# A change to a kernel

A Trainium2 kernel in raw Bass. Each change is traced through the code before it is run; then its result is given, and at the end why.

## The inputs

From the reference program:

~~~python
D_MODEL = 1024
BATCH = 1
SEQ = 512
DEPTH = 2
CHUNK = 64
HEAD_DIM = 64
A_HEADS = 8
A_LEFT_CHUNKS = 8
A_BAND = (A_LEFT_CHUNKS + 1) * CHUNK
REL_CLIP = 128
A_WIDTH = A_HEADS * HEAD_DIM
B_HEADS = 8
B_KV_HEADS = 2
B_WINDOW = 128
B_LEFT_CHUNKS = B_WINDOW // CHUNK - 1
B_BAND = (B_LEFT_CHUNKS + 1) * CHUNK
B_WIDTH = B_HEADS * HEAD_DIM
B_KV_WIDTH = B_KV_HEADS * HEAD_DIM
N_BRANCHES = 2
IN_COLS = 3 * A_WIDTH + B_WIDTH + 2 * B_KV_WIDTH + N_BRANCHES * D_MODEL
D_FF = 2816
N_EXPERTS = 8
TOP_K = 2
D_FF_EXPERT = 1408
N_DENSE = (DEPTH + 1) // 2
N_MOE = DEPTH // 2
EPS = 1e-6
NEG_INF = -1e30
kernel_name = "hybrid_chunk_relpos_swa_sink_moe"
_drawn_inputs = setup_inputs
def setup_inputs(seed: int = 0) -> dict:
    key = jax.random.key(seed)
    ks = jax.random.split(key, 20)
    def nrm(k, shape, scale):
        return jax.random.normal(k, shape, jnp.float32) * scale
    return {
        "x": nrm(ks[0], (BATCH, SEQ, D_MODEL), 1.0),
        "norm_mix": 1.0 + nrm(ks[1], (DEPTH, D_MODEL), 0.05),
        "w_in": nrm(ks[2], (DEPTH, D_MODEL, IN_COLS), D_MODEL ** -0.5),
        "b_gate": nrm(ks[3], (DEPTH, N_BRANCHES * D_MODEL), 0.1),
        "rel_bias": nrm(ks[4], (DEPTH, A_HEADS, 2 * REL_CLIP + 1), 0.1),
        "sinks": nrm(ks[5], (DEPTH, B_HEADS), 0.5),
        "w_branch_a": nrm(ks[6], (DEPTH, A_WIDTH, D_MODEL), A_WIDTH ** -0.5),
        "w_branch_b": nrm(ks[7], (DEPTH, B_WIDTH, D_MODEL), B_WIDTH ** -0.5),
        "w_out": nrm(ks[8], (DEPTH, D_MODEL, D_MODEL), D_MODEL ** -0.5),
        "norm_ffn": 1.0 + nrm(ks[9], (DEPTH, D_MODEL), 0.05),
        "ffn_w_gate": nrm(ks[10], (N_DENSE, D_MODEL, D_FF), D_MODEL ** -0.5),
        "ffn_w_up": nrm(ks[11], (N_DENSE, D_MODEL, D_FF), D_MODEL ** -0.5),
        "ffn_w_down": nrm(ks[12], (N_DENSE, D_FF, D_MODEL), D_FF ** -0.5),
        "w_router": nrm(ks[13], (N_MOE, D_MODEL, N_EXPERTS), D_MODEL ** -0.5),
        "moe_w_gate": nrm(ks[14], (N_MOE, N_EXPERTS, D_MODEL, D_FF_EXPERT), D_MODEL ** -0.5),
        "moe_w_up": nrm(ks[15], (N_MOE, N_EXPERTS, D_MODEL, D_FF_EXPERT), D_MODEL ** -0.5),
        "moe_w_down": nrm(ks[16], (N_MOE, N_EXPERTS, D_FF_EXPERT, D_MODEL), D_FF_EXPERT ** -0.5),
        "norm_final": 1.0 + nrm(ks[17], (D_MODEL,), 0.05),
    }
def setup_inputs(seed=0):
    import zlib
    import numpy as np
    out = dict(_drawn_inputs(seed))
    spreads = {}
    factors = {'b_gate': 3.989, 'rel_bias': 2.921, 'sinks': 3.804}
    for name, (base, spread) in spreads.items():
        noise = np.random.default_rng([zlib.crc32(name.encode()), seed]).standard_normal(out[name].shape)
        drawn = base * np.exp(spread * noise) if base else spread * noise
        out[name] = __import__('jax').numpy.asarray(drawn.astype(out[name].dtype))
    for name, factor in factors.items():
        out[name] = (out[name] * factor).astype(out[name].dtype)
    return out
~~~

## The kernel

This version passes the check below. Parts that the changes do not touch are left out, as marked.

~~~python
from contextlib import ExitStack
import concourse.bass as bass
from concourse import mybir
F32 = mybir.dt.float32
F32R = mybir.dt.float32r
BF16 = mybir.dt.bfloat16
U32 = mybir.dt.uint32
I32 = mybir.dt.int32
ALU = mybir.AluOpType
ACT = mybir.ActivationFunctionType
AX = mybir.AxisListType
P = 128
D = 1024
T = 512
DEPTH = 2
KD = D // P
TT = T // P
HEADS = 8
HD = 64
D_FF = 2816
KF = D_FF // P
EPS = 1e-6
SCALE = HD ** -0.5
MASKED = -1e30
UNIT = 8 * P
RAW = 4
SPL = 2
N_PROJ, N_V, N_GATE, N_BR, N_OUT = 13, 5, 16, 8, 8
U_V = N_PROJ
U_GATE = U_V + N_V
U_BR = U_GATE + N_GATE
U_OUT = U_BR + N_BR
N_MIX = U_OUT + N_OUT
# ... lines 34 to 36 left out
N_FFN = N_GU + N_DOWN
MIX_START = (0, N_MIX + N_FFN)
FFN_START = N_MIX
STEPS = 2 * HEADS * TT
# ... lines 41 to 49 left out
TAIL = P // 2
# ... lines 51 to 54 left out
def build_kernel(nc, xT, g_mix, w_in, b_gate, rel_ext, sinks, w_a, w_b, w_out, g_ffn, w_gu, w_down, w_router,
                 moe_gu, moe_down, g_ffn_row, g_final_row, out):
    ctx = ExitStack()
    with ctx:
        def sb(name, shape, dt=F32, where=ctx):
            return where.enter_context(nc.sbuf_tensor(name, shape, dt))
        def sem(name):
            return ctx.enter_context(nc.semaphore(name))
# ... lines 63 to 77 left out
        raw = sb("raw", [P, RAW, UNIT], F32, dense)
        w_hi = sb("w_hi", [P, SPL, UNIT], F32R, dense)
        w_lo = sb("w_lo", [P, SPL, UNIT], F32R, dense)
        attn = ExitStack()
        gated_place = ExitStack()
        gates = sb("gates", [P, N_GATE, T], F32, gated_place)
        gated_place.close()
        merged_place = ExitStack()
        merged = sb("merged", [P, N_GATE, T], F32R, merged_place)
        merged_place.close()
        k_hi = sb("k_hi", [P, HEADS, T], F32R, attn)
        k_lo = sb("k_lo", [P, HEADS, T], F32R, attn)
        kb_hi = sb("kb_hi", [P, 2, T], F32R, attn)
        kb_lo = sb("kb_lo", [P, 2, T], F32R, attn)
        q_both = sb("q_both", [P, 2 * HEADS, T], F32R, attn)
        v_both = sb("v_both", [P, TT, 2 * N_V, P], F32R, attn)
        probs = sb("probs", [P, 2, T], F32, attn)
# ... lines 95 to 108 stand in the diff
        attn.close()
        ffn = ExitStack()
        a_hi = sb("a_hi", [P, KF, T], F32R, ffn)
        a_lo = sb("a_lo", [P, KF, T], F32R, ffn)
        silu = sb("silu", [P, 2, T], F32, ffn)
# ... lines 114 to 125 left out
        before = sb("before", [P, P], BF16, routed)
# ... lines 127 to 159 left out
        ps = ctx.enter_context(nc.psum_tensor("ps", [P, 8, T], F32))
        S_BANK, T_BANK, O_BANK, SUM_BANK = 2, 4, 6, 7
        SQ_BANK, IDLE_BANK = 2, 6
        UNIT_BANKS, LOGIT_BANK = (0, 1, 4, 5), 6
        raw_full = [sem(f"raw_full{i}") for i in range(RAW)]
        hi_ready, lo_ready = sem("hi_ready"), sem("lo_ready")
        unit_done = sem("unit_done")
        gains_in, small_in = sem("gains_in"), sem("small_in")
        x_in = [sem(f"x_in{k}") for k in range(KD)]
        basics, consts = sem("basics"), sem("consts")
        const_step = sem("const_step")
        drained_act, drained_dve = sem("drained_act"), sem("drained_dve")
        x_updated, squared, summed = sem("x_updated"), sem("squared"), sem("summed")
        mean_ready, norm_root, rinv_ready, diag_ready, rinv_spread = (sem(n) for n in ("mean_ready", "norm_root", "rinv_ready", "diag_ready", "rinv_spread"))
        rms_ready, h_hi_ready, h_lo_ready = sem("rms_ready"), sem("h_hi_ready"), sem("h_lo_ready")
        kq_scaled, kq_hi_ready = sem("kq_scaled"), sem("kq_hi_ready")
        gate_scaled, ffn_scaled, up_scaled = sem("gate_scaled"), sem("ffn_scaled"), sem("up_scaled")
        vT_scaled, vT_turned, v_hi_ready, v_lo_ready = sem("vT_scaled"), sem("vT_turned"), sem("v_hi_ready"), sem("v_lo_ready")
# ... lines 178 to 184 stand in the diff
        silu_ready, act_ready, a_hi_ready, a_lo_ready = sem("silu_ready"), sem("act_ready"), sem("a_hi_ready"), sem("a_lo_ready")
        out_sent = sem("out_sent")
        m_full = [sem(f"m_full{i}") for i in range(M_RAW)]
        m_hi_ready, m_lo_ready, m_done = sem("m_hi_ready"), sem("m_lo_ready"), sem("m_done")
# ... lines 189 to 233 left out
        def step(s):
            hh, qb = s // TT, s % TT
            if hh < HEADS:
                return dict(hh=hh, qb=qb, a=True, rows=HD * (hh % 2), v=hh, keys=(k_hi[:, hh, :], k_lo[:, hh, :]),
                            k0=0, nk=(qb + 1) * P)
            j, g = (hh - HEADS) // 2, hh % 2
            k0 = max(qb - 1, 0) * P
            return dict(hh=hh, qb=qb, a=False, rows=HD * g, v=HEADS + g, head=j + 4 * g, keys=(kb_hi[:, g, :], kb_lo[:, g, :]),
                        k0=k0, nk=(qb + 1) * P - k0)
        def own_blocks(s):
            st = step(s)
# ... lines 245 to 255 left out
        def split_of(n, c0, c1):
            return w_hi[:, n % SPL, c0:c1], w_lo[:, n % SPL, c0:c1]
        def gain_of(j):
            return j // 2 + DEPTH * (j % 2)
        def x_bank(t):
            return (0, 4)[t % 2]
# ... lines 262 to 268 stand in the diff
            if 4 <= u < 12:
                return [(own[g], q_both[:, 2 * (u - 4) + g, :], None, other[g]) for g in range(2)]
            hi, lo = (k_hi[:, 2 * u:2 * u + 2, :], k_lo[:, 2 * u:2 * u + 2, :]) if u < 4 else (kb_hi, kb_lo)
            return [(own[g], hi[:, g, :], lo[:, g, :], other[g]) for g in range(2)]
        K_UNITS = (0, 1, 2, 3, 12)
        def y_tiles(hh):
            return q_both[:, hh // 2 * 2, :], q_both[:, hh // 2 * 2 + 1, :]
        block = ctx.enter_context(nc.Block())
        @block.sync
        def _(sp):
            def load(n, src):
                if n >= RAW:
                    sp.wait_ge(lo_ready, n - RAW + 1)
                sp.dma_start(raw[:, n % RAW, 0:src.shape[1]], src).then_inc(raw_full[n % RAW], 16)
            def load_x(k):
                sp.dma_start(xs[:, k, :], xT[:, k, :]).then_inc(x_in[k], 16)
            sp.dma_start(gains[:, 0:DEPTH, :], g_mix).then_inc(gains_in, 16)
# ... lines 286 to 293 left out
            sp.dma_start(gains[:, DEPTH:2 * DEPTH, :], g_ffn).then_inc(gains_in, 16)
            sp.dma_start(bg[:], b_gate).then_inc(small_in, 16)
            for layer in range(DEPTH):
                sp.dma_start(sink[:, layer, :], bass.AP(tensor=sinks.tensor, offset=layer * HEADS, ap=[[0, P], [1, HEADS]])).then_inc(small_in, 16)
                sp.dma_start(far[:, layer, :], bass.AP(tensor=rel_ext.tensor, offset=layer * HEADS * 384,
                                                       ap=[[0, P], [384, HEADS]]), allow_slow_non_contiguous=True).then_inc(small_in, 16)
            for layer in range(DEPTH):
# ... lines 301 to 309 stand in the diff
                    for u in range(N_GU):
                        load(FFN_START + u, w_gu[u])
                    for u in range(N_DOWN):
                        c = 8 * (u % 3) * P
                        load(FFN_START + N_GU + u, w_down[u // 3, :, c:c + DOWN_TILES[u % 3] * P])
            load(U_ROUTER, w_router)
            sp.wait_ge(x_updated, 3 * KD)
# ... lines 317 to 350 left out
        def _(pool):
# ... lines 352 to 362 left out
            pool.affine_select(out=flip[:], in_=flip[:], compare_op=ALU.not_equal, fill=1.0, base=1 - P,
                               pattern=[[1, P]], channel_multiplier=1).then_inc(consts, 1)
# ... lines 365 to 367 left out
            pool.memset(alibi[HD:P, 0:2 * HD], -MASKED).then_inc(const_step, 1)
            pool.wait_ge(const_step, 4)
            pool.memset(alibi[0:HD, 0:HD], -MASKED).then_inc(const_step, 1)
            pool.wait_ge(const_step, 5)
            pool.memset(alibi[0:HD, 3 * HD:4 * HD], -MASKED).then_inc(const_step, 1)
            pool.wait_ge(const_step, 6)
            pool.sem_inc(consts, 1)
            def double_keys(layer):
                for u in K_UNITS:
                    pool.wait_ge(drained_dve, layer * N_PROJ + u + 1)
# ... lines 378 to 383 stand in the diff
                else:
                    pool.wait_ge(rinv_spread, 2 * (i // HEADS) + 1)
                pool.dma_start(bias[:], bass.AP(tensor=rel_ext.tensor, offset=i * 384, ap=[[1, P], [1, 2 * P]])).then_inc(bias_in, 16)
                pool.wait_ge(bias_in, 16 * (i + 1))
# ... lines 388 to 393 stand in the diff
                ins.then_inc(pool_step, 1)
                pool.wait_ge(pool_step, steps[0])
            pool.wait_ge(bias_masked, DEPTH * HEADS)
            pool.wait_ge(x_updated, 3 * KD)
# ... lines 398 to 423 left out
            def where_used(p, sl, second_round, move):
                rows = (P, TAIL)[sl]
# ... lines 426 to 471 left out
            for t in range(2):
                pool.wait_ge(scaled, t + 1)
                pool.tensor_tensor(x_rows[:, t, :], x_rows[:, t, :], gf_row, ALU.mult).then_inc(pool_out, 1)
        @block.scalar
        def _(act_):
            A = act_
            def split_hi(n, cols=UNIT):
                A.wait_ge(raw_full[n % RAW], 16 * (n // RAW + 1))
                if n >= SPL:
                    A.wait_ge(unit_done, n - SPL + 1)
                A.activation(split_of(n, 0, cols)[0], raw[:, n % RAW, 0:cols], ACT.Copy).then_inc(hi_ready, 1)
            def square(i, k):
                if i < KD:
                    A.wait_ge(x_in[k], 16)
                else:
                    A.wait_ge(x_updated, i - KD + 1)
# ... lines 488 to 490 left out
            def warm_root():
                A.activation(warm[:], eps[:], ACT.Sqrt)
            def root(j):
                A.wait_ge(mean_ready, j + 1)
# ... lines 495 to 507 stand in the diff
                A.activation(x_rows[:, t, :], rows, ACT.Copy)
                A.activation(h_rows[:, t, :], rows, ACT.Copy, scale=rinv[:, 3, t:t + 1]).then_inc(x_copied, 1)
            def h_split_hi(i):
                j, k = i // KD, i % KD
# ... lines 512 to 515 left out
                else:
                    A.wait_ge(x_updated, i - KD + 1)
                    if i == KD:
                        A.wait_ge(gains_in, 32)
                A.activation(h_hi[:, k, :], xs[:, k, :], ACT.Copy, scale=gains[:, gain_of(j), k:k + 1]).then_inc(h_hi_ready, 1)
            def spread_rms(j):
                A.wait_ge(rinv_spread, j + 1)
                A.activation(rms_inv[:], ps[:, SUM_BANK, :], ACT.Copy).then_inc(rms_ready, 1)
# ... lines 524 to 533 left out
            for layer in range(DEPTH):
                n0 = MIX_START[layer]
# ... lines 536 to 543 left out
                for u in range(N_PROJ):
# ... lines 545 to 549 left out
                    for own, hi, _, _ in halves(u):
                        A.activation(hi[own, :], ps[own, unit_bank(u), :], ACT.Copy,
                                     scale=SCALE if 4 <= u < 12 else 1.0).then_inc(kq_hi_ready, 1)
                for u in range(N_V + 1):
                    n = n0 + U_V + u
                    if u < N_V:
                        A.wait_ge(unit_done, n + 1)
                        split_hi(n + 2)
                    if u >= 1:
                        i = layer * N_V + u - 1
                        A.wait_ge(vT_turned, i + 1)
                        A.activation(v_both[:, :, 2 * (u - 1):2 * u, 0:HD],
                                     ps[:, T_BANK + i % 2, :].rearrange("p (t h c) -> p t h c", h=2, c=HD),
                                     ACT.Copy).then_inc(v_hi_ready, 1)
                if layer == 0:
                    A.wait_ge(consts, 4)
                bias_tile(layer * 2 * HEADS, O_BANK)
                for tick in range(STEPS + 6):
# ... lines 568 to 574 stand in the diff
                        A.activation(pT_hi[:, own_blocks(tick - 2), :],
                                     ps[:, T_BANK + s % 2, 0:st["nk"]].rearrange("p (b c) -> p b c", c=P),
                                     ACT.Copy).then_inc(pT_hi_ready, 1)
                    if tick < STEPS:
# ... lines 579 to 589 stand in the diff
                        A.wait_ge(unit_done, n + 1)
                        split_hi(n + 2)
                    if (tick - 6) in GATES_AT:
                        g = GATES_AT[tick - 6]
                        A.wait_ge(gate_scaled, layer * N_GATE + g + 1)
                        A.activation(gates[:, g, :], gates[:, g, :], ACT.Tanh, scale=0.5,
                                     bias=bg[:, layer, g:g + 1]).then_inc(drained_act, 1)
                    if tick >= 8 and tick % 4 == 0:
                        hh = (tick - 8) // 4
                        H = layer * 2 * HEADS + hh
                        st = step(4 * hh)
# ... lines 601 to 622 stand in the diff
                    n = n0 + U_OUT + u
                    A.wait_ge(unit_done, n + 1)
                    if layer == 0 or n + 2 <= last:
                        split_hi(n + 2)
                    square((norm_i + 1) * KD + u, u)
                    h_split_hi((norm_i + 1) * KD + u)
                root(norm_i + 1)
                if layer == 0:
                    split_hi(FFN_START + 2)
                    spread_rms(norm_i + 1)
                    for u in range(N_GU):
                        n = FFN_START + u
                        A.wait_ge(unit_done, n + 1)
# ... lines 636 to 638 left out
                        if u % 2 == 0:
                            A.wait_ge(ffn_scaled, f + 1)
# ... lines 641 to 742 left out
        def _(V):
            def split_lo(n, cols=UNIT):
                V.wait_ge(hi_ready, n + 1)
                hi, lo = split_of(n, 0, cols)
                V.tensor_tensor(lo, raw[:, n % RAW, 0:cols], hi.bitcast(F32), ALU.subtract).then_inc(lo_ready, 1)
            def lo_of(out, full, hi):
                return V.tensor_tensor(out, full, hi.bitcast(F32), ALU.subtract)
            def sum_squares(i, k):
# ... lines 751 to 755 left out
                else:
                    V.wait_ge(summed, i)
                    V.tensor_tensor(norm[:], norm[:], ps[:, SQ_BANK + i % 2, :], ALU.add).then_inc(summed, 1)
            def h_split_lo(i):
                j, k = i // KD, i % KD
                V.wait_ge(h_hi_ready, i + 1)
                V.scalar_tensor_tensor(out=h_lo[:, k, :], in0=xs[:, k, :], scalar=gains[:, gain_of(j), k:k + 1],
                                       in1=h_hi[:, k, :].bitcast(F32), op0=ALU.mult, op1=ALU.subtract).then_inc(h_lo_ready, 1)
            def rms(j):
                V.wait_ge(norm_root, j + 1)
                V.reciprocal(rinv[:, j, :], root_[:]).then_inc(rinv_ready, 1)
                if j < 3:
                    V.wait_ge(rinv_ready, j + 1)
                    V.tensor_tensor(norm[:].rearrange("p (t c) -> p t c", c=P), ident[:].unsqueeze(1).to_broadcast([P, TT, P]),
                                    rinv[:, j, :].unsqueeze(2).to_broadcast([P, TT, P]), ALU.mult).then_inc(diag_ready, 1)
            def scaled(out, bank):
                return V.tensor_tensor(out, ps[:, bank, :], rms_inv[:], ALU.mult)
# ... lines 773 to 780 stand in the diff
                V.wait_ge(consts, 4)
            split_lo(0)
            for k in range(4):
                h_split_lo(k)
            split_lo(1)
# ... lines 786 to 789 left out
            for layer in range(DEPTH):
                n0 = MIX_START[layer]
# ... lines 792 to 814 left out
                for u in range(N_V + 1):
                    if u < N_V:
                        i = layer * N_V + u
                        V.wait_ge(unit_done, n0 + U_V + u + 1)
                        if i >= 2:
                            V.wait_ge(vT_turned, i - 1)
                        scaled(probs[:, i % 2, :], unit_bank(U_V + u)).then_inc(vT_scaled, 1)
                        split_lo(n0 + U_V + u + 2)
                    if u >= 1:
                        i = layer * N_V + u - 1
                        V.wait_ge(v_hi_ready, i + 1)
                        lo_of(v_both[:, :, 2 * (u - 1):2 * u, HD:P],
                              ps[:, T_BANK + i % 2, :].rearrange("p (t h c) -> p t h c", h=2, c=HD),
                              v_both[:, :, 2 * (u - 1):2 * u, 0:HD]).then_inc(v_lo_ready, 1)
                for tick in range(STEPS + 6):
                    if tick < STEPS:
                        s, st = layer * STEPS + tick, step(tick)
                        c, nk, sc = s % 4, st["nk"], ps[:, S_BANK + s % 2, :]
                        V.wait_ge(scores_ready, s + 1)
# ... lines 834 to 852 stand in the diff
                        s, st = layer * STEPS + tick - 2, step(tick - 2)
                        nk = st["nk"]
                        V.wait_ge(pT_hi_ready, s + 1)
                        mine = own_blocks(tick - 2)
                        lo_of(pT_lo[:, mine, :], ps[:, T_BANK + s % 2, 0:nk].rearrange("p (b c) -> p b c", c=P),
                              pT_hi[:, mine, :]).then_inc(pT_lo_ready, 1)
                    if (tick - 4) in GATES_AT:
                        g = GATES_AT[tick - 4]
# ... lines 861 to 902 stand in the diff
                    if layer == 0 or n + 2 <= last:
                        split_lo(n + 2)
                    V.wait_ge(unit_done, n + 1)
                    V.tensor_tensor(xs[:, u, :], xs[:, u, :], ps[:, T_BANK + n % 2, :], ALU.add).then_inc(x_updated, 1)
# ... lines 907 to 909 left out
                if layer == 0:
                    split_lo(FFN_START + 2)
                    V.wait_ge(rms_ready, norm_i + 2)
                    for u in range(N_GU):
                        n = FFN_START + u
                        f = u // 2
                        V.wait_ge(unit_done, n + 1)
                        if u % 2 == 0:
                            scaled(silu[:, f % 2, :], UNIT_BANKS[u % 4]).then_inc(ffn_scaled, 1)
                        else:
                            if f >= 2:
                                V.wait_ge(a_lo_ready, f - 1)
                            scaled(act[:, f % 2, :], UNIT_BANKS[u % 4]).then_inc(up_scaled, 1)
# ... lines 923 to 1009 left out
            def turned_x(done, sl):
                for hb in range(2):
                    V.wait_ge(xt_hi_ready, done + (2 * sl + hb + 1))
                    hi, lo = parts_of(xt_hi, xt_lo, xt_both, sl, 4 * hb, 4 * hb + 4)
# ... lines 1014 to 1018 left out
            def passes(first, sections, always_both):
                with V.Fori(0, sections) as i:
                    def pass_of(slots):
                        moves0 = T_MOVES * first
                        for u in range(M_UNITS):
# ... lines 1024 to 1045 left out
                            if u in TURNED_AT:
                                c = TURNED_AT[u]
                                nb = CHUNKS[c]
                                for sl in range(slots):
                                    V.wait_ge(at_hi_ready, i * 6 + (6 * first + 2 * c + sl + 1))
                                    hi, lo = parts_of(at_hi, at_lo, at_both, sl, 4 * c, 4 * c + nb)
# ... lines 1052 to 1090 left out
        def _(E):
            def unit_ready(n):
                E.wait_ge(lo_ready, n + 1)
            def tile_products(n, i, bank, hi, lo, first, final):
                wh, wl = split_of(n, i * P, (i + 1) * P)
                E.matmul(ps[:, bank, :], wh, hi, start=first, stop=False)
                E.matmul(ps[:, bank, :], wh, lo, start=False, stop=False)
                return E.matmul(ps[:, bank, :], wl, hi, start=False, stop=final)
# ... lines 1099 to 1148 left out
            for layer in range(DEPTH):
                n0 = MIX_START[layer]
# ... lines 1151 to 1183 left out
                E.wait_ge(drained_dve, dve0 + N_PROJ)
                E.wait_ge(consts, 4)
                E.wait_ge(k_doubled, 16 * 4 * len(K_UNITS) * (layer + 1))
                def turn_bias(hh, bank):
                    i = layer * HEADS + hh
# ... lines 1189 to 1194 stand in the diff
                        n = n0 + U_GATE + g
                        if tick % 4 == 0 and half == 0:
                            unit_ready(n)
                            if g < 2:
                                E.wait_ge(vT_scaled, layer * N_V + N_V - 1 + g)
                            else:
                                E.wait_ge(gate_scaled, layer * N_GATE + g - 1)
                        k = 2 * (tick % 4) + half
                        mm = tile_products(n, k, n % 2, h_hi[:, k, :], h_lo[:, k, :], k == 0, k == KD - 1)
                        if k == KD - 1:
                            mm.then_inc(unit_done, 1)
                    if 2 <= tick < STEPS + 2:
                        s, st = layer * STEPS + tick - 2, step(tick - 2)
                        E.wait_ge(probs_ready, s + 1)
                        if s >= 2:
                            E.wait_ge(pT_lo_ready, s - 1)
                        if st["qb"] == 0 and st["hh"] < HEADS - 1:
                            turn_bias(st["hh"] + 1, T_BANK + s % 2)
                        for b in range(st["nk"] // P):
                            tr = E.transpose(ps[:, T_BANK + s % 2, b * P:(b + 1) * P], probs[:, s % 2, b * P:(b + 1) * P], ident[:])
                        tr.then_inc(pT_ready, 1)
# ... lines 1216 to 1229 stand in the diff
                        hh = pair // 2
                        v = step(2 * pair)["v"]
                        products = pair_products(pair)
                        if half == 0:
                            E.wait_ge(pT_lo_ready, 2 * p + 2)
                            if pair % 2 == 0 and hh >= 2:
                                E.wait_ge(y_added, layer * 2 * HEADS + hh - 1)
                        for j, (kt, b, q, nq) in enumerate(products):
                            if (j >= len(products) // 2) == (half == 1):
                                out = ps[:, O_BANK + hh % 2, q * P:(q + nq) * P]
                                p_hi, p_lo = (part[:, b:b + nq, :].rearrange("p b c -> p (b c)") for part in (pT_hi, pT_lo))
                                E.matmul(out, v_both[:, kt, v, :], p_hi, start=j == 0, stop=False)
# ... lines 1242 to 1274 stand in the diff
                        f = u // 2
# ... lines 1276 to 1282 stand in the diff
                        unit_ready(n)
                        if part == 0 and m >= 2:
                            E.wait_ge(x_updated, KD + m - 1)
                        for t in range(DOWN_TILES[part]):
                            f = 8 * part + t
# ... lines 1288 to 1290 left out
                        mm.then_inc(unit_done, 1)
# ... lines 1292 to 1297 left out
            mm.then_inc(unit_done, 1)
# ... lines 1299 to 1405 left out
def host_layout(i):
# ... lines 1407 to 1409 left out
    A, Bw = 512, 512
# ... lines 1411 to 1417 left out
    both = lambda fn, w: f(np.stack([fn(np.asarray(w)[l]) for l in range(2)]))
# ... lines 1419 to 1433 left out
    return dict(
# ... lines 1435 to 1437 left out
        w_a=both(lambda w: units(w, 4, 2), i["w_branch_a"]),
        w_b=both(lambda w: units(w[cb], 4, 2), i["w_branch_b"]),
# ... lines 1440 to 1459 left out
~~~

## The check

Each version is built for the chip and then run in the instruction-level simulator with its race detector on. The run must end, and the outputs must be finite and agree with the reference within bounds. A version can fail by a data race, a semaphore race, a deadlock, NaN or inf, wrong values, a read of memory that it has not written, or a refusal by the build. The simulator fills memory that was never written with NaN and refuses most reads of bytes that still belong to an earlier tile. The race detector takes semaphore waits and drains, with what follows from them, as order. Queue order serves between TensorE's matmuls and transposes, except in the row-tile case below; on another engine it does not order a compute instruction's write after an earlier compute instruction's read, whatever the distance. It also counts as data races, when nothing orders them, two engines on one PSUM bank and 32-partition quadrant, reads included; two matmuls from different row tiles of one tiling mode into one bank and quadrant; and two Pool instructions in which different Q7 cores both read or both write the same 16 partitions, the cores being counted from each operand's start partition. A wait on an engine's compute instruction covers its earlier compute instructions. Most reads of SBUF or PSUM bytes last written under another tensor's name are refused, padding included.

## Change 1, to the kernel above

~~~diff
--- before.py
+++ after.py
@@ -95,14 +95,13 @@
         pT_hi = sb("pT_hi", [P, PT_BLOCKS, P], F32R, attn)
         pT_lo = sb("pT_lo", [P, PT_BLOCKS, P], F32R, attn)
         bias = norm[:, 0:2 * P]
-        bias_t = sb("bias_t", [P, 2, T], F32, attn)
+        bias_t = sb("bias_t", [P, 2, T + 1], F32, attn)
         y_other = sb("y_other", [P, T], F32, attn)
         y_sum = sb("y_sum", [P, T], F32, attn)
         flip = sb("flip", [P, P], F32, attn)
         alibi = sb("alibi", [P, 2 * P], F32, attn)
         far = sb("far", [P, DEPTH, HEADS], F32, attn)
         sink = sb("sink", [P, DEPTH, HEADS], F32, attn)
-        nsink = sb("nsink", [P, DEPTH, HEADS], F32, attn)
         nfar = sb("nfar", [P, DEPTH, HEADS], F32, attn)
         bg = sb("bg", [P, DEPTH, N_GATE], F32, attn)
         stat = sb("stat", [P, 6, 4], F32, attn)
@@ -178,7 +177,7 @@
         bias_in, bias_masked, bias_turned, bias_ready = sem("bias_in"), sem("bias_masked"), sem("bias_turned"), sem("bias_ready")
         k_doubled = sem("k_doubled")
         scores_ready, nmax_ready = sem("scores_ready"), sem("nmax_ready")
-        sink_exp, exp_ready, denom, rcp_ready, probs_ready = sem("sink_exp"), sem("exp_ready"), sem("denom"), sem("rcp_ready"), sem("probs_ready")
+        exp_ready, rcp_ready, probs_ready, sink_column = sem("exp_ready"), sem("rcp_ready"), sem("probs_ready"), sem("sink_column")
         pT_ready, pT_hi_ready, pT_lo_ready, pv_done = sem("pT_ready"), sem("pT_hi_ready"), sem("pT_lo_ready"), sem("pv_done")
         y_moved, y_added, y_hi_ready, y_lo_ready = sem("y_moved"), sem("y_added"), sem("y_hi_ready"), sem("y_lo_ready")
         gated, merged32, merged_hi, merged_lo = sem("gated"), sem("merged32"), sem("merged_hi"), sem("merged_lo")
@@ -262,7 +261,10 @@
         def unit_bank(u):
             return UNIT_BANKS[u % 4] if u < N_PROJ else u % 2
         def branch_banks(i):
-            return (2, 4) if i % 2 == 0 else (6, 0)
+            return (2, 4) if i % 2 == 0 else (0, 6)
+        def term(m, which):
+            return (probs[:, which, :], (y_sum, y_other)[which][:])[m % 2] if m % 2 == 0 else (y_sum, y_other)[which][:]
+        BRANCHES = ((0, 0), (0, 1), (1, 0), (1, 1), (0, 2), (1, 2), (0, 3), (1, 3))
         GATES_AT = {4 * g: g for g in range(N_GATE)}
         def halves(u):
             own, other = (slice(0, HD), slice(HD, P)), (slice(HD, P), slice(0, HD))
@@ -301,9 +303,8 @@
                 n = MIX_START[layer]
                 for u in range(0 if layer else RAW, U_BR):
                     load(n + u, w_in[layer, u])
-                for i in range(N_BR // 2):
-                    load(n + U_BR + 2 * i, w_a[layer, i])
-                    load(n + U_BR + 2 * i + 1, w_b[layer, i])
+                for j, (which, i) in enumerate(BRANCHES):
+                    load(n + U_BR + j, (w_a, w_b)[which][layer, i])
                 for u in range(N_OUT):
                     load(n + U_OUT + u, w_out[layer, u])
                 if layer == 0:
@@ -378,6 +379,32 @@
                     for own, hi, lo, other in halves(u):
                         pool.dma_start(hi[other, :], hi[own, :]).then_inc(k_doubled, 16)
                         pool.dma_start(lo[other, :], lo[own, :]).then_inc(k_doubled, 16)
+            def gate_lo(layer, g):
+                n = MIX_START[layer] + U_GATE + g + 2
+                hi, lo = split_of(n, 0, UNIT)
+                pool.wait_ge(hi_ready, n + 1)
+                pool.wait_ge(lo_ready, n)
+                pool.tensor_tensor(lo, raw[:, n % RAW, :], hi.bitcast(F32), ALU.subtract).then_inc(lo_ready, 1)
+                pool.wait_ge(lo_ready, n + 1)
+            def distance_tile(layer, hh):
+                H = layer * 2 * HEADS + hh
+                head = step(TT * hh)["head"]
+                if hh == HEADS:
+                    pool.wait_ge(consts, 4)
+                pool.wait_ge(nmax_ready, TT * (H - 1))
+                pool.tensor_scalar(bias_t[:, H % 2, 2 * P:T], alibi[:], -2.0 ** -(head + 1), None, ALU.mult)
+                pool.wait_ge(bias_ready, H)
+                pool.tensor_copy(bias_t[:, H % 2, T:T + 1], sink[:, layer, head:head + 1]).then_inc(bias_ready, 1)
+            def head_split(layer, hh):
+                H = layer * 2 * HEADS + hh
+                r = step(4 * hh)["rows"]
+                y_hi, y_lo = y_tiles(hh)
+                pool.wait_ge(y_added, H + 1)
+                pool.tensor_copy(y_hi[r:r + HD, :], y_sum[r:r + HD, :]).then_inc(y_hi_ready, 1)
+                pool.wait_ge(y_hi_ready, H + 1)
+                pool.tensor_tensor(y_lo[r:r + HD, :], y_sum[r:r + HD, :], y_hi[r:r + HD, :].bitcast(F32),
+                                   ALU.subtract).then_inc(y_lo_ready, 1)
+                pool.wait_ge(y_lo_ready, H + 1)
             for i in range(DEPTH * HEADS):
                 if i % HEADS:
                     pool.wait_ge(bias_turned, i)
@@ -388,6 +415,17 @@
                 pool.memset(bias[HD:P, 3 * HD:4 * HD], MASKED).then_inc(bias_masked, 1)
                 if i % HEADS == 0:
                     double_keys(i // HEADS)
+                pool.wait_ge(bias_masked, i + 1)
+                if i % HEADS >= 2:
+                    gate_lo(i // HEADS, i % HEADS - 2)
+                if i % HEADS >= 3:
+                    head_split(i // HEADS, i % HEADS - 3)
+                if i % HEADS == HEADS - 1:
+                    for j in range(HEADS - 2, 2 * HEADS):
+                        gate_lo(i // HEADS, j)
+                        head_split(i // HEADS, j - 1)
+                        if j + 2 < 2 * HEADS:
+                            distance_tile(i // HEADS, j + 2)
             steps = [0]
             def one(ins):
                 steps[0] += 1
@@ -495,13 +533,9 @@
                 A.activation(root_[:], ps[:, SUM_BANK, 0:TT], ACT.Sqrt, bias=eps[:, 0:1]).then_inc(norm_root, 1)
             def bias_tile(H, bank):
                 layer, hh = H // (2 * HEADS), H % (2 * HEADS)
-                if hh < HEADS:
-                    A.wait_ge(bias_turned, layer * HEADS + hh + 1)
-                    A.activation(bias_t[:, H % 2, 2 * P:], ps[:, bank, 2 * P:], ACT.Identity,
-                                 bias=nfar[:, layer, hh:hh + 1]).then_inc(bias_ready, 1)
-                else:
-                    A.activation(bias_t[:, H % 2, 2 * P:], alibi[:], ACT.Copy,
-                                 scale=-2.0 ** -(step(TT * hh)["head"] + 1)).then_inc(bias_ready, 1)
+                A.wait_ge(bias_turned, layer * HEADS + hh + 1)
+                A.activation(bias_t[:, H % 2, 2 * P:T], ps[:, bank, 2 * P:], ACT.Identity,
+                             bias=nfar[:, layer, hh:hh + 1]).then_inc(bias_ready, 1)
             def x_copy(t):
                 A.wait_ge(x_turned, t + 1)
                 rows = ps[:, x_bank(t):x_bank(t) + 2, :].rearrange("p b c -> p (b c)")
@@ -568,7 +602,7 @@
                     if 2 <= tick < STEPS + 2:
                         s, st = layer * STEPS + tick - 2, step(tick - 2)
                         A.wait_ge(pT_ready, s + 1)
-                        if st["qb"] == 0 and st["hh"] < 2 * HEADS - 1:
+                        if st["qb"] == 0 and st["hh"] < HEADS - 1:
                             bias_tile(layer * 2 * HEADS + st["hh"] + 1, T_BANK + s % 2)
                         if s >= 4:
                             A.wait_ge(pv_done, s // 2 - 1)
@@ -579,11 +613,12 @@
                         s, st = layer * STEPS + tick, step(tick)
                         A.wait_ge(nmax_ready, s + 1)
                         c = s % 4
-                        if not st["a"]:
-                            A.activation(stat[:, 3, c:c + 1], sink[:, layer, st["head"]:st["head"] + 1], ACT.Exp,
-                                         bias=stat[:, 1, c:c + 1]).then_inc(sink_exp, 1)
-                        A.activation(probs[:, s % 2, 0:st["nk"]], ps[:, S_BANK + s % 2, 0:st["nk"]], ACT.Exp, scale=-1.0,
-                                     bias=stat[:, 1, c:c + 1], accum_out=stat[:, 2, c:c + 1]).then_inc(exp_ready, 1)
+                        if st["a"]:
+                            A.activation(probs[:, s % 2, 0:st["nk"]], ps[:, S_BANK + s % 2, 0:st["nk"]], ACT.Exp, scale=-1.0,
+                                         bias=stat[:, 1, c:c + 1], accum_out=stat[:, 2, c:c + 1]).then_inc(exp_ready, 1)
+                        else:
+                            A.activation(probs[:, s % 2, 0:st["nk"] + 1], probs[:, s % 2, 0:st["nk"] + 1], ACT.Exp, scale=-1.0,
+                                         bias=stat[:, 1, c:c + 1], accum_out=stat[:, 2, c:c + 1]).then_inc(exp_ready, 1)
                     if (tick - 4) in GATES_AT:
                         g = GATES_AT[tick - 4]
                         n = n0 + U_GATE + g
@@ -601,22 +636,18 @@
                         r = st["rows"]
                         A.wait_ge(pv_done, 2 * (H + 1))
                         A.activation(y_other[r:r + HD, :], ps[HD - r:P - r, O_BANK + hh % 2, :], ACT.Copy).then_inc(y_moved, 1)
-                    if tick >= 9 and tick % 4 == 1:
-                        hh = (tick - 9) // 4
-                        H = layer * 2 * HEADS + hh
-                        r = step(4 * hh)["rows"]
-                        A.wait_ge(y_added, H + 1)
-                        A.activation(y_tiles(hh)[0][r:r + HD, :], y_sum[r:r + HD, :], ACT.Copy).then_inc(y_hi_ready, 1)
-                for i in range(N_BR // 2):
-                    n = n0 + U_BR + 2 * i
-                    A.wait_ge(unit_done, n + 1)
-                    split_hi(n + 2)
-                    A.wait_ge(unit_done, n + 2)
-                    split_hi(n + 3)
-                    for mm in range(2):
+                n = n0 + U_BR
+                H, r = (layer + 1) * 2 * HEADS - 1, step(4 * (2 * HEADS - 1))["rows"]
+                A.wait_ge(y_hi_ready, H)
+                A.wait_ge(y_added, H + 1)
+                A.activation(y_tiles(2 * HEADS - 1)[0][r:r + HD, :], y_sum[r:r + HD, :], ACT.Copy).then_inc(y_hi_ready, 1)
+                for j, (which, i) in enumerate(BRANCHES):
+                    A.wait_ge(unit_done, n + j + 1)
+                    split_hi(n + j + 2)
+                    for mm in range(2 if which else 0):
                         m = layer * KD + 2 * i + mm
                         A.wait_ge(merged32, m + 1)
-                        A.activation(merged[:, 2 * (2 * i + mm), :], probs[:, 0, :], ACT.Copy, scale=0.5).then_inc(merged_hi, 1)
+                        A.activation(merged[:, 2 * (2 * i + mm), :], term(mm, 0), ACT.Copy, scale=0.5).then_inc(merged_hi, 1)
                 last = n0 + N_MIX
                 warm_root()
                 for u in range(N_OUT):
@@ -773,8 +804,7 @@
             def small_consts():
                 V.wait_ge(small_in, 16 * N_SMALL)
                 V.tensor_scalar(bg[:], bg[:], 0.5, None, ALU.mult)
-                V.tensor_scalar(nfar[:], far[:], -1.0, None, ALU.mult)
-                V.tensor_scalar(nsink[:], sink[:], -1.0, None, ALU.mult).then_inc(consts, 1)
+                V.tensor_scalar(nfar[:], far[:], -1.0, None, ALU.mult).then_inc(consts, 1)
                 V.wait_ge(consts, 3)
                 V.scalar_tensor_tensor(out=alibi[:], in0=alibi[:], scalar=-1.0, in1=alibi[:], op0=ALU.mult,
                                        op1=ALU.max).then_inc(consts, 1)
@@ -834,19 +864,23 @@
                         H = layer * 2 * HEADS + st["hh"]
                         if st["qb"] == 0:
                             V.wait_ge(bias_ready, H + 1)
-                        V.tensor_tensor_reduce(out=sc[:, 0:nk], in0=sc[:, 0:nk], in1=bias_t[:, H % 2, T - nk:], scale=-1.0,
-                                               scalar=-MASKED if st["a"] else nsink[:, layer, st["head"]:st["head"] + 1],
-                                               op0=ALU.add, op1=ALU.min, accum_out=stat[:, 1, c:c + 1]).then_inc(nmax_ready, 1)
+                        if st["a"]:
+                            V.tensor_tensor_reduce(out=sc[:, 0:nk], in0=sc[:, 0:nk], in1=bias_t[:, H % 2, T - nk:T], scale=-1.0,
+                                                   scalar=-MASKED, op0=ALU.add, op1=ALU.min,
+                                                   accum_out=stat[:, 1, c:c + 1]).then_inc(nmax_ready, 1)
+                        else:
+                            if tick < STEPS // 2 + 2:
+                                V.memset(sc[:, 2 * P:2 * P + 1], 0.0).then_inc(sink_column, 1)
+                                V.wait_ge(sink_column, 2 * layer + tick - STEPS // 2 + 1)
+                            V.wait_ge(pT_ready, s - 1)
+                            V.tensor_tensor_reduce(out=probs[:, s % 2, 0:nk + 1], in0=sc[:, 2 * P - nk:2 * P + 1],
+                                                   in1=bias_t[:, H % 2, T - nk:T + 1], scale=-1.0, scalar=-MASKED,
+                                                   op0=ALU.add, op1=ALU.min, accum_out=stat[:, 1, c:c + 1]).then_inc(nmax_ready, 1)
                     if 1 <= tick < STEPS + 1:
                         s, st = layer * STEPS + tick - 1, step(tick - 1)
                         c, nk, t = s % 4, st["nk"], probs[:, s % 2, :]
                         V.wait_ge(exp_ready, s + 1)
-                        den = stat[:, 2, c:c + 1]
-                        if not st["a"]:
-                            V.tensor_tensor(stat[:, 4, c:c + 1], den, stat[:, 3, c:c + 1], ALU.add).then_inc(denom, 1)
-                            V.wait_ge(denom, layer * STEPS // 2 + tick - STEPS // 2)
-                            den = stat[:, 4, c:c + 1]
-                        V.reciprocal(stat[:, 5, c:c + 1], den).then_inc(rcp_ready, 1)
+                        V.reciprocal(stat[:, 5, c:c + 1], stat[:, 2, c:c + 1]).then_inc(rcp_ready, 1)
                         V.wait_ge(rcp_ready, s + 1)
                         V.tensor_scalar(t[:, 0:nk], t[:, 0:nk], stat[:, 5, c:c + 1], None, ALU.mult).then_inc(probs_ready, 1)
                     if 2 <= tick < STEPS + 2:
@@ -861,42 +895,57 @@
                         n = n0 + U_GATE + g
                         V.wait_ge(unit_done, n + 1)
                         scaled(gates[:, g, :], n % 2).then_inc(gate_scaled, 1)
-                        split_lo(n + 2)
-                    if tick >= 8 and tick % 4 == 0:
-                        hh = (tick - 8) // 4
+                    if tick >= 9 and tick % 4 == 1:
+                        hh = (tick - 9) // 4
                         H = layer * 2 * HEADS + hh
                         st = step(4 * hh)
                         r = st["rows"]
                         V.wait_ge(y_moved, H + 1)
+                        if hh >= 2:
+                            V.wait_ge(y_lo_ready, H - 1)
                         V.tensor_tensor(y_sum[r:r + HD, :], ps[r:r + HD, O_BANK + hh % 2, :], y_other[r:r + HD, :],
                                         ALU.add).then_inc(y_added, 1)
-                    if tick >= 9 and tick % 4 == 1:
-                        hh = (tick - 9) // 4
-                        r = step(4 * hh)["rows"]
-                        y_hi, y_lo = y_tiles(hh)
-                        V.wait_ge(y_hi_ready, layer * 2 * HEADS + hh + 1)
-                        lo_of(y_lo[r:r + HD, :], y_sum[r:r + HD, :], y_hi[r:r + HD, :]).then_inc(y_lo_ready, 1)
-                for i in range(N_BR // 2):
-                    n = n0 + U_BR + 2 * i
-                    split_lo(n + 2)
-                    split_lo(n + 3)
-                    V.wait_ge(unit_done, n + 2)
-                    V.wait_ge(drained_act, N_GATE * (layer + 1))
-                    for mm in range(2):
-                        m = layer * KD + 2 * i + mm
-                        za, zb = branch_banks(i)
-                        if m:
-                            V.wait_ge(merged_lo, m)
-                        V.scalar_tensor_tensor(out=probs[:, 1, :], in0=gates[:, 2 * (2 * i + mm) + 1, :], scalar=1.0,
-                                               in1=ps[:, zb + mm, :], op0=ALU.add, op1=ALU.mult)
-                        V.scalar_tensor_tensor(out=probs[:, 0, :], in0=gates[:, 2 * (2 * i + mm), :], scalar=1.0,
-                                               in1=ps[:, za + mm, :], op0=ALU.add, op1=ALU.mult).then_inc(gated, 1)
-                        V.wait_ge(gated, m + 1)
-                        V.tensor_tensor(probs[:, 0, :], probs[:, 0, :], probs[:, 1, :], ALU.add).then_inc(merged32, 1)
-                        V.wait_ge(merged_hi, m + 1)
-                        V.scalar_tensor_tensor(out=merged[:, 2 * (2 * i + mm) + 1, :], in0=probs[:, 0, :], scalar=0.5,
-                                               in1=merged[:, 2 * (2 * i + mm), :].bitcast(F32), op0=ALU.mult,
-                                               op1=ALU.subtract).then_inc(merged_lo, 1)
+                n = n0 + U_BR
+                H, r = (layer + 1) * 2 * HEADS - 1, step(4 * (2 * HEADS - 1))["rows"]
+                y_hi, y_lo = y_tiles(2 * HEADS - 1)
+                V.wait_ge(y_hi_ready, H + 1)
+                V.wait_ge(y_lo_ready, H)
+                lo_of(y_lo[r:r + HD, :], y_sum[r:r + HD, :], y_hi[r:r + HD, :]).then_inc(y_lo_ready, 1)
+                V.wait_ge(lo_ready, n + 2)
+                def gated_sum(i, mm):
+                    m = layer * KD + 2 * i + mm
+                    za, zb = branch_banks(i)
+                    if m >= 2:
+                        V.wait_ge(merged_lo, m - 1)
+                    V.scalar_tensor_tensor(out=term(mm, 1), in0=gates[:, 2 * (2 * i + mm) + 1, :], scalar=1.0,
+                                           in1=ps[:, zb + mm, :], op0=ALU.add, op1=ALU.mult)
+                    V.scalar_tensor_tensor(out=term(mm, 0), in0=gates[:, 2 * (2 * i + mm), :], scalar=1.0,
+                                           in1=ps[:, za + mm, :], op0=ALU.add, op1=ALU.mult).then_inc(gated, 1)
+                def merge(i, mm):
+                    m = layer * KD + 2 * i + mm
+                    V.wait_ge(gated, m + 1)
+                    V.tensor_tensor(term(mm, 0), term(mm, 0), term(mm, 1), ALU.add).then_inc(merged32, 1)
+                def merge_lo(i, mm):
+                    m = layer * KD + 2 * i + mm
+                    V.wait_ge(merged_hi, m + 1)
+                    V.scalar_tensor_tensor(out=merged[:, 2 * (2 * i + mm) + 1, :], in0=term(mm, 0), scalar=0.5,
+                                           in1=merged[:, 2 * (2 * i + mm), :].bitcast(F32), op0=ALU.mult,
+                                           op1=ALU.subtract).then_inc(merged_lo, 1)
+                for j, (which, i) in enumerate(BRANCHES):
+                    if which == 0:
+                        split_lo(n + j + 2)
+                        continue
+                    V.wait_ge(unit_done, n + j + 1)
+                    if i == 0:
+                        V.wait_ge(drained_act, N_GATE * (layer + 1))
+                        V.wait_ge(y_lo_ready, H + 1)
+                    gated_sum(i, 0)
+                    merge(i, 0)
+                    gated_sum(i, 1)
+                    merge_lo(i, 0)
+                    split_lo(n + j + 2)
+                    merge(i, 1)
+                    merge_lo(i, 1)
                 last = n0 + N_MIX
                 for u in range(N_OUT):
                     n = n0 + U_OUT + u
@@ -1189,6 +1238,19 @@
                     E.wait_ge(bias_masked, i + 1)
                     E.matmul(ps[:, bank, 2 * P:], flip[:], bias, start=True, stop=True).then_inc(bias_turned, 1)
                 turn_bias(0, O_BANK)
+                def branch_tile(j, which, i, mm_, k):
+                    y_hi, y_lo = y_tiles(2 * (4 * which + k))
+                    return tile_products(n0 + U_BR + j, 4 * mm_ + k, branch_banks(i)[which] + mm_, y_hi, y_lo, k == 0, k == 3)
+                def first_branch(part, half):
+                    mm_, k = part // 2, 2 * (part % 2) + half
+                    if part == 0 and half == 0:
+                        unit_ready(n0 + U_BR)
+                        E.wait_ge(y_lo_ready, layer * 2 * HEADS + HEADS)
+                    if k == 0:
+                        E.wait_ge(nmax_ready, (layer + 1) * STEPS - 1 + mm_)
+                    mm = branch_tile(0, 0, 0, mm_, k)
+                    if mm_ == 1 and k == 3:
+                        mm.then_inc(unit_done, 1)
                 for tick in range(STEPS + 4):
                     def gate_part(half):
                         g = tick // 4
@@ -1216,14 +1278,18 @@
                     if tick < STEPS:
                         s, st = layer * STEPS + tick, step(tick)
                         k0, nk, qb = st["k0"], st["nk"], st["qb"]
-                        if s >= 2:
+                        if tick >= 2 and not step(tick - 2)["a"]:
+                            E.wait_ge(nmax_ready, s - 1)
+                        elif s >= 2:
                             E.wait_ge(exp_ready, s - 1)
-                        out = ps[:, S_BANK + s % 2, 0:nk]
+                        out = ps[:, S_BANK + s % 2, 0:nk] if st["a"] else ps[:, S_BANK + s % 2, 2 * P - nk:2 * P]
                         q = q_both[:, st["hh"], qb * P:(qb + 1) * P]
                         hi, lo = st["keys"]
                         E.matmul(out, q, hi[:, k0:k0 + nk], start=True, stop=False)
                         E.matmul(out, q, lo[:, k0:k0 + nk], start=False, stop=True).then_inc(scores_ready, 1)
                         gate_part(0)
+                    if tick >= STEPS:
+                        first_branch(tick - STEPS, 0)
                     if 4 <= tick:
                         pair, half = (tick - 4) // 2, tick % 2
                         p = layer * STEPS // 2 + pair
@@ -1242,33 +1308,41 @@
                                 mm = E.matmul(out, v_both[:, kt, v, :], p_lo, start=False, stop=j == len(products) - 1)
                         if half == 1:
                             mm.then_inc(pv_done, 1)
+                        if tick >= STEPS:
+                            first_branch(tick - STEPS, 1)
                     if tick < STEPS:
                         gate_part(1)
-                E.wait_ge(y_lo_ready, (layer + 1) * 2 * HEADS)
-                E.wait_ge(gate_scaled, (layer + 1) * N_GATE)
-                for i in range(N_BR // 2):
+                for j, (which, i) in enumerate(BRANCHES):
+                    if j == 0:
+                        continue
+                    if j == 1:
+                        E.wait_ge(gate_scaled, (layer + 1) * N_GATE)
+                    if j == 2:
+                        E.wait_ge(y_lo_ready, (layer + 1) * 2 * HEADS)
                     if i >= 2:
-                        E.wait_ge(merged_lo, layer * KD + 2 * (i - 1))
-                    for which, bank in enumerate(branch_banks(i)):
-                        n = n0 + U_BR + 2 * i + which
-                        unit_ready(n)
-                        for mm_ in range(2):
-                            for k in range(4):
-                                y_hi, y_lo = y_tiles(2 * (4 * which + k))
-                                mm = tile_products(n, 4 * mm_ + k, bank + mm_, y_hi, y_lo, k == 0, k == 3)
-                        mm.then_inc(unit_done, 1)
-                for u in range(N_OUT):
+                        E.wait_ge(merged32, layer * KD + 2 * (i - 1))
+                    unit_ready(n0 + U_BR + j)
+                    for mm_ in range(2):
+                        for k in range(4):
+                            mm = branch_tile(j, which, i, mm_, k)
+                    mm.then_inc(unit_done, 1)
+                def out_tiles(u, k0, k1):
                     n = n0 + U_OUT + u
                     unit_ready(n)
-                    if u >= 2:
-                        E.wait_ge(x_updated, 2 * layer * KD + u - 1)
-                    if u == 0:
-                        E.wait_ge(merged_lo, layer * KD + KD - 2)
-                    for k in range(KD):
-                        if u == 0 and k >= KD - 2:
+                    for k in range(k0, k1):
+                        if k >= KD - 2 and u == 0:
                             E.wait_ge(merged_lo, layer * KD + k + 1)
                         mm = tile_products(n, k, T_BANK + n % 2, merged[:, 2 * k, :], merged[:, 2 * k + 1, :], k == 0, k == KD - 1)
-                    mm.then_inc(unit_done, 1)
+                    if k1 == KD:
+                        mm.then_inc(unit_done, 1)
+                E.wait_ge(merged_lo, layer * KD + KD - 2)
+                out_tiles(0, 0, KD - 1)
+                out_tiles(1, 0, 4)
+                out_tiles(0, KD - 1, KD)
+                out_tiles(1, 4, KD)
+                for u in range(2, N_OUT):
+                    E.wait_ge(x_updated, 2 * layer * KD + u - 1)
+                    out_tiles(u, 0, KD)
                 if layer == 0:
                     first_units(FFN_START, 1, UNIT_BANKS, KD)
                     for u in range(2, N_GU):
@@ -1276,7 +1350,8 @@
                         if f >= 2:
                             E.wait_ge(ffn_scaled if u % 2 == 0 else up_scaled, f - 1)
                         x_unit(FFN_START + u, UNIT_BANKS[u % 4])
-                    E.wait_ge(act_ready, KF)
+                    E.wait_ge(ffn_scaled, KF)
+                    E.wait_ge(up_scaled, KF - 1)
                     for u in range(N_DOWN):
                         n = FFN_START + N_GU + u
                         m, part = u // 3, u % 3
~~~

### Trace

1. The hunks in order.
   - `bias_t` grows to 513 columns a slot; `nsink` goes.
   - Semaphores `sink_exp` and `denom` go; `sink_column` is new.
   - `branch_banks` odd becomes (0, 6). `term` and `BRANCHES` are new, and weight loads follow `BRANCHES`.
   - Pool gains `gate_lo`, `distance_tile` and `head_split`.
   - ACT `bias_tile` keeps only heads below 8. ACT exp of window heads runs in place on `probs`.
   - ACT and VectorE keep only head 15's split.
   - VectorE puts the sink in as column 256 of the score bank.
   - VectorE adds y one tick later and restructures the merge.
   - TensorE starts the first branch unit at ticks 64 to 67, reorders the branches and interleaves output units 0 and 1.
   - The FFN wait on `act_ready` becomes two waits.

2. `lo_ready` has two producers. Does a wait meet the wrong one? VectorE's last split before the gates is U_V+6 = U_GATE+1, leaving U_GATE+2. `gate_lo(0)` has n = U_GATE+2 and waits `lo_ready >= n`, and each later call chains. `gate_lo(15)` has n = U_BR+1 and leaves U_BR+2. VectorE waits `lo_ready, n + 2` before `split_lo(n+2)`. The chain is total. The `w_lo` slot is free because `hi_ready` n+1 follows ACT's wait on `unit_done` n-1.

3. Does Pool's order deadlock? Iteration i masks bias i, needed by TensorE at tick 4i-2. It then runs `gate_lo(i-2)`, whose hi part comes at ACT tick 4i-4 and which TensorE needs at tick 4i. `head_split(i-3)` needs `y_added` from VectorE tick 4i-3. The next mask is needed at tick 4i+2. In the second part, j's split is ready at tick 4j+4, head j-1 at 4j+5, and the tile for j+2 is needed at tick 4j+8. VectorE's `y_lo_ready, H - 1` names head hh-2, split an iteration or more earlier. Counts: gates 0..5 and 6..15; heads 0..4 and 5..14; tiles 8..15. No cycle.

4. `bias_ready`: ACT makes 1..8 per layer and Pool waits `bias_ready, H` before each of 9..16. ACT's 17th follows `nmax_ready` of layer 0, which followed the 16th. The slot of H is free at `nmax_ready` 4(H-1), which ends head H-2. Who writes alibi and sink before Pool reads? The `consts, 4` wait covers VectorE's alibi write and its `small_in` wait. `consts` still gets one increment from `nfar`.

5. Different Q7 cores on the same partitions: `head_split` starts at row 0 or 64 and is bounded by waits on `y_hi_ready` and `y_lo_ready`. `gate_lo` ends by waiting on itself. The mask memset is followed by `bias_masked, i + 1`. `distance_tile` covers 128 rows and is followed by a self-waiting `gate_lo`. All operands are SBUF, as the Trainium skill's PSUM page requires of GpSimd.

6. The sink column. Step 32: nk=128, keys in columns 128:256, column 256 memset to 0. in1 is `bias_t[:, ., 384:513]`, 129 wide. Step 33 has nk=256: in0 is 0:257 and in1 is 256:513. The output is minus (score + bias), the last one minus sink, so the min is minus the max. Exp with scale -1 gives exp(sink-max), and the accumulator includes it. That is the old denominator. Columns above 256 are not touched afterwards, and later score matmuls write only up to 256. A start matmul clears bits, not data (the Trainium skill, PSUM page). Layer 1 memsets again, with counts 3 and 4.

7. Is the memset unordered with ACT's exp of step 30? TensorE waited `exp_ready` 31 before step 32, and VectorE waited `scores_ready` 33. For step 34 TensorE waits `nmax_ready` 33, enough since ACT no longer reads that bank.

8. The new write of `probs` at step s: transposes of s-2 are covered by `pT_ready, s - 1`, which TensorE issues before scores s. They waited `probs_ready`, so VectorE's own old read is covered too. ACT's in-place exp follows `nmax_ready`. The `stat` rows rotate by 4 and are covered by `exp_ready` and `rcp_ready`.

9. y tiles overwrite q slots hh//2*2 and +1. Head 0 is added at VectorE tick 9, after `scores_ready` 10; slot 1 was last read at step 7. `y_other` for head hh is written after `pv_done`, and TensorE had waited `y_added` for hh-2. Head 15: ACT waits `y_hi_ready` 15 of the layer, VectorE waits `y_lo_ready` 15, and only then comes 16. No mixed increments.

10. Early branch: banks 2 and 3, steps 62 and 63. Waits are `nmax_ready` 63 for mm_=0 and 64 for mm_=1. It reads heads 0..7, with `y_lo_ready` 8. j=1 takes banks 0,1 after all `gate_scaled`; j=2 takes 4,5 and j=3 takes 6,7 after all y. j=4 and j=5 wait `merged32` 2, which ends reads of 2..5; j=6 and j=7 wait 4, which ends reads of 0,1,6,7.

11. The merge: `term(0, .)` is `probs`, `term(1, .)` is `y_sum`, `y_other`. The first write of `y_sum` follows `y_lo_ready` H+1, so all splits have read it. m=2 waits `merged_lo` 1, m=3 waits 2: the same buffer two before. `merged` shares bytes with `gates`: slot 2m is written after `merged32` m+1 and slot 2m+1 later, both after their gates are read. TensorE reads `merged` under its own name.

12. Deadlock in the merge? j=2: VectorE's `merge_lo(0)` needs ACT, which has passed `split_hi(n+4)` after `unit_done` n+3. `split_lo(n+4)` follows, then `merge(1)`. TensorE's j=3 has its split from VectorE j=1. j=7 makes U_OUT+1 ready before the last merge. This holds together.

13. Output units: unit 0 runs k=0..6, unit 1 k=0..3, then unit 0's k=7, then unit 1's rest, in banks 4 and 5. The groups sit in different banks, so no start clears the other. `merged_lo` 6, 7, 8 are waited before k=5, 6, 7 are used. Completion order is 0 then 1.

14. FFN: `ffn_scaled` 22 covers bank 4 (u=42) and `up_scaled` 21 covers bank 1 (u=41). u=43 in bank 5 may be unread when down starts. The down bank and the waits on a parts are in lines left out; `act_ready` never covered the last lo part, so a further wait must have stood there in the passing code. Should m=0 use bank 4, m=1's bank 5 would follow consumption of part 21. The printed lines show no fault.

15. Space: +8 bytes and -64 bytes, a shrink.

16. No fault is found. The riskiest new access is VectorE's `probs` write ahead of exp, closed by `V.wait_ge(pT_ready, s - 1)`. The loosened FFN wait is the residue of doubt. A pass is forecast.

Verdict before the run: it passes the check (chance of passing: 84 in 100).

### Result

The version passed the check. It also gave the right result on a Trainium2 chip.

## Why change 1 passed

A near version failed with a data race:

~~~text
RaceCondition: Serialization hazard (Pool instruction with Q7 core 0 writing SBUF partitions 64-79 then Pool instruction with Q7 core 4 writing SBUF partitions 64-79): the earlier instruction is Pool instruction #44 and engine Pool is only synchronized with Pool instructions through #42 when the current instruction issues; two Q7 cores both reading, or both writing, the same 16 SBUF partitions at the same time can corrupt data and hang the Pool engine (seen on trn2 hardware). Make the Pool engine wait for the earlier instruction's completion before it issues the current one.
Earlier instruction:
[cut]
~~~

From that version to this one:

~~~diff
--- before.py
+++ after.py
@@ -386,4 +386,5 @@
                 pool.wait_ge(lo_ready, n)
                 pool.tensor_tensor(lo, raw[:, n % RAW, :], hi.bitcast(F32), ALU.subtract).then_inc(lo_ready, 1)
+                pool.wait_ge(lo_ready, n + 1)
             def distance_tile(layer, hh):
                 H = layer * 2 * HEADS + hh
@@ -404,4 +405,5 @@
                 pool.tensor_tensor(y_lo[r:r + HD, :], y_sum[r:r + HD, :], y_hi[r:r + HD, :].bitcast(F32),
                                    ALU.subtract).then_inc(y_lo_ready, 1)
+                pool.wait_ge(y_lo_ready, H + 1)
             for i in range(DEPTH * HEADS):
                 if i % HEADS:
@@ -414,4 +416,5 @@
                 if i % HEADS == 0:
                     double_keys(i // HEADS)
+                pool.wait_ge(bias_masked, i + 1)
                 if i % HEADS >= 2:
                     gate_lo(i // HEADS, i % HEADS - 2)
~~~

Moving splits onto Pool could most easily have broken in Pool's own order. It now runs operands starting at partition 64 beside operands starting at partition 0. The message's rule counts Q7 cores from the operand's start. `pool.memset(bias[HD:P, 3 * HD:4 * HD], MASKED)` therefore has core 0 writing partitions 64-79, while `gate_lo`'s 128-row `lo` write has core 4 writing them.

The waits inside `gate_lo` on `hi_ready` and `lo_ready` name ScalarE's split and the previous low part, not the memset. The new `pool.wait_ge(bias_masked, i + 1)` orders the pair.

The near version lacked that wait and the two closing waits. Its message (core 0, then core 4, synchronized only through #42) likely names this memset and the first `gate_lo`, at i = 2. It does not name the pair.

The other two waits serve similar pairs. An odd head's `y_lo` write starts at row 64 and is followed by a full-height `gate_lo` or `distance_tile`; `pool.wait_ge(y_lo_ready, H + 1)` covers it. A full-height `gate_lo` before an odd head's `y_hi` write is covered by `pool.wait_ge(lo_ready, n + 1)`. Versions lacking only one of the three were not run.

The trace in hindsight. Step 5 decided it: it names the mask wait, `gate_lo`'s self-wait and, among the waits of `head_split`, the one on `y_lo_ready`, the three lines that the near version lacked.

Step 6 is false in "Columns above 256 are not touched afterwards". From tick 64 `first_branch` writes all 512 columns of banks 2 and 3. This is harmless, since it waits for `nmax_ready` 63 and 64 in layer 0, and layer 1 sets column 256 again.

Step 14 rested on left-out lines for the down banks and the waits on the low parts. The pass settles that doubt for the simulator, and the correct chip result agrees with it. The counts in steps 2, 3, 10 and 13 recount correctly.

To carry over. When work moves onto Pool, list neighbouring Pool instructions whose operands start at different partitions. Check that a completion wait or an explicit drain separates any pair in which different Q7 cores, counted from each start, both read or both write the same 16 partitions.
